# A change to a kernel

A Trainium2 kernel in raw Bass. Each change is traced through the code before it is run; then its result is given, and at the end why.

## The inputs

From the reference program:

~~~python
D_MODEL = 1024
BATCH = 1
SEQ = 256
DEPTH = 2
ATT_HEADS = 8
ATT_QK_DIM = 64
ATT_V_DIM = 2 * ATT_QK_DIM
ATT_QK_WIDTH = ATT_HEADS * 2 * ATT_QK_DIM
ATT_WIDTH = ATT_HEADS * ATT_V_DIM
ROPE_THETA = 10000.0
Q_BLOCK = 128
CONV_WIDTH = 1024
CONV_KERNEL = 31
DN_HEADS = 8
DN_HEAD_DIM = 128
DN_WIDTH = DN_HEADS * DN_HEAD_DIM
DN_SHORT_CONV = 4
DN_CHUNK = 64
N_BRANCHES = 3
RMS_EPS = 1e-6
LN_EPS = 1e-5
IN_WIDTHS = (ATT_QK_WIDTH, ATT_QK_WIDTH, ATT_WIDTH, ATT_WIDTH,
             2 * CONV_WIDTH, CONV_WIDTH,
             DN_WIDTH, DN_WIDTH, DN_WIDTH, DN_WIDTH, DN_HEADS, DN_HEADS,
             N_BRANCHES * D_MODEL)
IN_DIM = sum(IN_WIDTHS)
_first_inputs = first_inputs
_narrow_inputs = first_inputs
CTX_LEN = 256
GRID_W = 64
N_HEADS = 8
N_KV_HEADS = 2
KV_GROUP = N_HEADS // N_KV_HEADS
HEAD_DIM = 128
ATTN_WIDTH = N_HEADS * HEAD_DIM
KV_WIDTH = N_KV_HEADS * HEAD_DIM
ROPE_AXIS_DIM = HEAD_DIM // 2
HYENA_WIDTH = D_MODEL // 2
HYENA_PROJ = 3 * HYENA_WIDTH
def setup_inputs(seed=0):
    out = dict(first_inputs(seed))
    for name, value in second_inputs(seed + 1).items():
        if name != "x":
            out[name + "_2"] = value
    return out
def setup_inputs(seed=0):
    import zlib
    import numpy as np
    out = dict(_drawn_inputs(seed))
    spreads = {}
    factors = {'ctx_2': 5.777,
     'b_mod_2': 5.959,
     'norm_mix_2': 3.162,
     'q_norm_2': 8.0,
     'k_norm_2': 8.0,
     'conv_b_2': 8.0,
     'filt_b1_2': 3.381,
     'filt_b2_2': 4.342,
     'filt_freq_2': 6.013,
     'norm_ffn_2': 2.822}
    for name, (base, spread) in spreads.items():
        noise = np.random.default_rng([zlib.crc32(name.encode()), seed]).standard_normal(out[name].shape)
        drawn = base * np.exp(spread * noise) if base else spread * noise
        out[name] = jnp.asarray(drawn.astype(out[name].dtype))
    for name, factor in factors.items():
        out[name] = (out[name] * factor).astype(out[name].dtype)
    return out
~~~

## The kernel

This version passes the check below. Parts that the changes do not touch are left out, as marked.

~~~python
import math
import numpy as np
import concourse.bass as bass
from concourse import mybir
from contextlib import ExitStack
P = 128
D = 1024
KD = D // P
T = 256
NT = T // P
DEPTH = 2
HEADS = 8
QK_DIM = 64
CONV_K = 31
SHORT_K = 4
HY = 512
KH = HY // P
HY_TAPS = 3
D_FF = 2816
KF = D_FF // P
N_MOD = 6
# ... lines 22 to 29 stand in the diff
def constants():
    f = np.float64
# ... lines 32 to 52 left out
    rot2 = np.zeros((P, P))
# ... lines 54 to 58 left out
    half = P // 2
# ... lines 60 to 66 left out
    tt = np.linspace(0.0, 1.0, T)[:, None]
# ... lines 68 to 90 left out
    for name, v in (("lam_init", [0.8 - 0.6 * math.exp(-0.3 * l) for l in range(DEPTH)]),):
        c[name] = np.tile(np.array(v)[None], (P, 1))
# ... lines 93 to 100 stand in the diff
           "dn_conv_w": DEPTH * 24 * SHORT_K, "dn_a_log": DEPTH * HEADS, "dn_dt_bias": DEPTH * HEADS,
           "dn_norm_w": DEPTH, "final_norm_w": KD, "lam_qk": DEPTH * 4 * QK_DIM, "w_ba": DEPTH * KD * 16,
           "c": KD * 2, "b_mod": DEPTH * N_MOD * KD, "norm_mix": DEPTH * KD, "q_norm": DEPTH, "k_norm": DEPTH,
# ... lines 104 to 106 left out
def starts(widths):
    at, out = 0, {}
    for k, n in widths.items():
        out[k] = at
# ... lines 111 to 116 stand in the diff
LAG = 2
ATT_STEPS = 2 * HEADS
# ... lines 119 to 149 left out
def chunk_order():
    out = []
    for l in range(DEPTH):
# ... lines 153 to 159 stand in the diff
        add("cz", EARLY_CZ // 2, EARLY_CZ)
        out += sum(att_fill(l), []) + mods(l, "att") + whole(sum(delta_fill(l), []))
        add("dz", 0, 8)
# ... lines 163 to 165 left out
    for l in range(DEPTH):
        add = lambda name, a, b: out.extend((name, l, i) for i in range(a, b))
# ... lines 168 to 179 left out
ORDER = chunk_order()
MOD_TURNS = [("modt", l, i) for l in range(DEPTH) for i in range(MODS)]
CHUNK = {x: j for j, x in enumerate(ORDER)}
TAKEN = [x for x in ORDER if x[0] in ("ag", "cz", "c_out", "az", "a_out", "dz", "d_out", "w_out", "oa", "oh", "w_out2", "down")
         or (x[0] == "gu" and x[2] % 2)]
# ... lines 185 to 200 stand in the diff
    AX = mybir.AxisListType
# ... lines 202 to 224 stand in the diff
        at_l = sb("at_l", 2, 2)
        lam = sb("lam", 8)
        mod = sb("mod", DEPTH, N_MOD * KD, 2)
        mod_rows = sb("mod_rows", 2, 512)
        gains = sb("gains", 2, KD, 2)
# ... lines 230 to 240 left out
        pg = ctx.enter_context(nc.psum_tensor("pg", [P, 4, 512], F32))
        ps = ctx.enter_context(nc.psum_tensor("ps", [P, 4, 512], F32))
        ps_flat = ps[:, :, :].rearrange("p a b -> p (a b)")
# ... lines 244 to 249 stand in the diff
        ident, ones, eps6, eps5 = C("ident"), C("ones"), C("eps6"), C("eps5")
        tab = C("tab1").rearrange("p (a b) -> p a b", a=2)
        assert CONST_AT["ident"] >= 4 * HY
# ... lines 253 to 257 left out
        V = cut(big, 4096, NT, D)
        U = cut(big, 6144, KD, CONV_K - 1 + T)
        DN = cut(big, 8432, 24, T)
        raw = cut(big, 14576, 4, SHORT_K - 1 + T)
        CV = X[:, :, T:2 * T]
# ... lines 263 to 281 left out
        VX = cut(big, 10240, KH, 2 * T)
        hraw = cut(big, 12288, 4, T + 2)
        VTK = cut(big, 13320, 4, HY)
        AF = cut(big, 0, KF, 2 * T)
        MG2 = [cut(big, at, KH, 2 * T)[:, m, :] for at in (4096, 8192) for m in range(KH)]
        W4 = cut(at_buf, 0, 2 * HY)
        HQ = cut(at_buf, 1024, T)
        RR = cut(at_buf, 1280, 3, T)
# ... lines 290 to 301 stand in the diff
        HN_BASE2 = [8, 11]
        ROPE2 = [16, 21]
        IT2 = [[(h, s, b) for h in range(HEADS) for s in range(n) for b in range(NT)] for n in N_SEQ]
        IT2_BASE = [0, len(IT2[0])]
        DQ_N, DK_N, ATT_N, DO_N = range(4)
# ... lines 307 to 312 left out
        early = slice(CONST_AT[EARLY[0]], CONST_AT[EARLY[1]])
        block = ctx.enter_context(nc.Block())
        @block.sync
        def _(sp):
# ... lines 317 to 323 stand in the diff
                for s in range(RING):
                    sp.wait_ge(sem("slot_free"), (r - 1) * RING + (s + 1))
                    sp.dma_start(ring[:, s, :], w_stream[bass.ds(r * RING + s, 1), :, :].rearrange("o p n -> p (o n)"))\
                        .then_inc(sem(f"weights{s}"), 16)
        @block.gpsimd
        def _(pool):
            links = [0]
            def link(ins):
                links[0] += 1
                ins.then_inc(sem("pool_link"), 1)
# ... lines 334 to 340 stand in the diff
            def conv_gate(l):
                for m in range(KD):
# ... lines 343 to 363 left out
            pool.memset(raw[:, :, 0:SHORT_K - 1], 0.0).then_inc(sem("raw_pad"), 1)
            for l in range(DEPTH):
# ... lines 366 to 368 left out
                conv_gate(l)
                for m in range(KD):
# ... lines 371 to 381 stand in the diff
                for m in range(KD):
                    merge("d_out", l, m, False)
                add_to_x("w_out", l, T)
            pool.wait_ge(sem("norm_h"), 3 * KD)
            pool.memset(hraw[:, :, 0:1], 0.0)
            pool.memset(hraw[:, :, T + 1:T + 2], 0.0).then_inc(sem("hraw_pad"), 1)
            for l in range(DEPTH):
                n = N_TOK[l]
                for m in range(KD):
                    g, y = taken("oa", l, 2 * m), taken("oa", l, 2 * m + 1)
                    drained("oa", l, 2 * m + 1)
                    pool.tensor_tensor(MG2[m][:, 0:n], take[:, g, 0:n], take[:, y, 0:n], MUL).then_inc(sem("take_used"), 2)
                for m in range(KD):
                    g, y = taken("oh", l, 2 * m), taken("oh", l, 2 * m + 1)
                    drained("oh", l, 2 * m + 1)
# ... lines 397 to 401 left out
                    pool.tensor_tensor(AF[:, i, 0:n], AF[:, i, 0:n], take[:, taken("gu", l, 2 * i + 1), 0:n], MUL)\
                        .then_inc(sem("take_used"), 1)
# ... lines 404 to 416 stand in the diff
            def drain_fill(items):
                for name, l, i in items:
                    if name == "mod":
                        k = MODS * l + i
                        if k >= 2:
                            act.wait_ge(sem("drained"), CHUNK[MOD_TURNS[k - 2]] + 1)
                        act.activation(mod_rows[0:2, i % 2, :], ready(CHUNK[name, l, i])[0:2, :], ACT.Copy).then_inc(sem("drained"), 1)
                    elif name == "modt":
                        drain(CHUNK[name, l, i], mod[:, l, 4 * i:4 * i + 4, :].rearrange("p a b -> p (a b)"), n=8)
                    elif name in ("cz", "az", "dz"):
                        to_take(name, l, i, ACT.Silu)
                    elif name == "hy2":
                        hyena_in(l, i)
                    else:
# ... lines 431 to 436 stand in the diff
                act.activation(hraw[:, s0:s0 + ns, 1:T + 1],
                               ready(CHUNK["hy2", l, j])[:, 0:n].rearrange("p (s t) -> p s t", s=ns), ACT.Copy)\
                    .then_inc(sem("drained"), 1)
            def norm_square(i, m):
# ... lines 441 to 443 left out
                if i == 3:
                    act.wait_ge(sem("norm_h"), 2 * KD + m + 1)
# ... lines 446 to 448 left out
                act.activation(H[:, m, 0:n], X[:, m, 0:n], ACT.Square).then_inc(sem("norm_sq"), 1)
# ... lines 450 to 456 left out
            def updates(i, put):
                for m in range(KD + 2):
                    if m < KD:
                        put(m)
                    if m >= 2:
# ... lines 462 to 474 stand in the diff
                    .then_inc(sem("hn_sq"), 1)
            def hn_root(i, cols, scale):
                act.wait_ge(sem("hn_ss"), i + 1)
                if i >= 1:
                    act.wait_ge(sem("hn_done"), i)
# ... lines 480 to 484 left out
            def filter_spectrum(l):
                act.wait_ge(sem("kf_ready"), l + 1)
                act.activation(KFT, ps[:, :, :], ACT.Copy).then_inc(sem("kf_done"), 1)
            def attention_exp(l, it):
# ... lines 489 to 491 left out
                for m in range(2):
                    ins = act.activation(AT_S[:, i % 2, m * T:m * T + e], AT_S[:, i % 2, m * T:m * T + e], ACT.Exp,
                                         bias=at_m[:, i % 2, m:m + 1], accum_out=at_l[:, i % 2, m:m + 1])
# ... lines 495 to 517 left out
            def delta(l, u):
# ... lines 519 to 526 left out
                for p in range(4):
                    h, c = 2 * u + p // 2, p % 2
                    ins = act.activation(DT[:, p * P:(p + 1) * P], DT[:, p * P:(p + 1) * P], ACT.Exp,
                                         bias=NGC[:, c, h:h + 1])
# ... lines 531 to 534 left out
                for s in range(1, 7):
                    fill()
                    act.wait_ge(sem("d_x"), 6 * i + s)
                    act.activation(XS, ps[:, 1, :], ACT.Copy).then_inc(sem("d_xs"), 1)
# ... lines 539 to 542 left out
                act.activation(VN[:, 0:2 * P], ps[:, 2, 2 * P:4 * P], ACT.Copy).then_inc(sem("d_vn0"), 1)
                fill()
                act.wait_ge(sem("d_s"), i + 1)
                act.activation(S1, ps[:, 3, 0:2 * P].rearrange("p (a b) -> p a b", a=2), ACT.Copy).then_inc(sem("d_s1"), 1)
                fill()
                act.wait_ge(sem("d_v1"), i + 1)
                act.activation(VN[:, 2 * P:4 * P], ps[:, 0, 0:2 * P], ACT.Copy).then_inc(sem("d_vn1"), 1)
                fill()
                act.wait_ge(sem("d_o"), i + 1)
                act.activation(DN[:, 2 * u:2 * u + 2, :], ps[:, 1, :].rearrange("p (a b) -> p a b", a=2), ACT.Copy).then_inc(sem("d_out"), 1)
            act.dma_start(cst[:, early], consts[:, early]).then_inc(sem("loaded"), 16)
            act.dma_start(prm[:, :], params).then_inc(sem("loaded"), 16)
            act.dma_start(ANGI, pos).then_inc(sem("loaded"), 16)
            for m in range(KD):
# ... lines 557 to 562 stand in the diff
            act.wait_ge(sem("ang"), 2)
# ... lines 564 to 566 left out
            for l in range(DEPTH):
                for m in range(KD):
                    to_take("ag", l, 2 * m)
# ... lines 570 to 579 stand in the diff
                for j in range(24):
# ... lines 581 to 584 left out
                    drain(CHUNK["dn", l, j], raw[:, j % 4, SHORT_K - 1:])
                    if j >= 2:
                        dn_silu(j - 2)
                    if j == 1:
                        act.wait_ge(sem("ln_ss"), l + 1)
                        act.activation(rstd[:, 0:T], ps[:, 1, 0:T], ACT.Sqrt, bias=eps5, scale=1.0 / D).then_inc(sem("ln_rms"), 1)
                    if j == 7:
                        act.wait_ge(sem("ln_normed"), l + 1)
                        for m in range(KD):
                            act.activation(CV[:, m, :], CV[:, m, :], ACT.Silu, bias=PR("conv_ln_b", l * KD + m),
                                           scale=PR("conv_ln_w", l * KD + m)).then_inc(sem("ln_silu"), 1)
# ... lines 596 to 621 left out
                act.wait_ge(sem("d_out"), 4 * (l + 1))
                if l == DEPTH - 1:
                    act.dma_start(X[:, :, T:2 * T], ctxT).then_inc(sem("ctx_loaded"), 16)
                    act.dma_start(W4[0:64, :], fw4[0]).then_inc(sem("w4_loaded"), 16)
                hn_square(DN[:, 0:8, :])
# ... lines 627 to 632 stand in the diff
                        filter_sin(0, FILTER_1.index(i) - 1)
# ... lines 634 to 639 stand in the diff
            def attention2_exp(i, s):
                n = 2 * T if s == 0 else T
                act.wait_ge(sem("a2_max"), i + 1)
                act.activation(AT_S[:, i % 2, 0:n], ps[:, i % 2, 0:n], ACT.Exp, bias=at_m[:, i % 2, 0:1],
                               scale=P ** -0.5, accum_out=at_l[:, i % 2, 0:1]).then_inc(sem("a2_exp"), 1)
            def attention2_turned(i, s):
# ... lines 646 to 648 left out
                    act.wait_ge(sem("a2_o"), i - 1)
# ... lines 650 to 655 stand in the diff
                    ins = act.activation(take[:, q % 4, s * T:(s + 1) * T], src[:, s * T:(s + 1) * T], ACT.Copy,
                                         scale=mod[:, l, which * KD + m, s:s + 1])
                ins.then_inc(sem("drained"), 1)
            for l in range(DEPTH):
# ... lines 660 to 662 left out
                for j in range(8):
                    drain(CHUNK["q2", l, j], Q2_[:, j, 0:n], n=n)
                    if l == 0 and j == 3:
                        act.wait_ge(sem("drained"), CHUNK["q2", l, j] + 1)
# ... lines 667 to 670 left out
                act.wait_ge(sem("drained"), CHUNK["q2", l, 7] + 1)
                hn_square(Q2_[:, 4:8, :] if l == 0 else Q2_[:, :, 0:T])
                for j in range(2):
                    drain(CHUNK["k2", l, j], K2_[:, j, :], n=2 * T)
# ... lines 675 to 694 left out
                act.activation(VTK[:, 0:2 * ns, :], ps[:, 0:2 * ns, :], ACT.Copy).then_inc(sem("vt_done"), 1)
                drain_fill(next(gaps))
                for s in range(ns):
                    act.wait_ge(sem("vf_ready"), 2 * l + s + 1)
                    act.activation(VFT, ps[:, :, :], ACT.Copy).then_inc(sem("vf_done"), 1)
# ... lines 700 to 702 left out
                drain_fill([("oh", l, i) for i in range(2 * KD)])
                updates(ffn_norm[l], lambda m: gated("w_out2", l, m, 2))
                modulate(ffn_norm[l], l, 1)
# ... lines 706 to 711 stand in the diff
                    if l == 0 and i in FILTER_2[1:4]:
                        filter_sin(1, FILTER_2.index(i) - 1)
# ... lines 714 to 716 left out
            act.wait_ge(sem("norm_h"), 8 * KD)
            act.dma_start(out, H[:, :, 0:T]).then_inc(sem("stored"), 16)
            act.wait_ge(sem("stored"), 16)
        @block.vector
        def _(dve):
# ... lines 722 to 726 left out
            def within_pi(dst, arg, n, tmp, shift=0.0):
# ... lines 728 to 736 left out
                link(dve.scalar_tensor_tensor(dst, tmp, -c3, dst, MUL, ADD))
                if shift:
                    link(dve.tensor_scalar(dst, dst, shift, None, ADD))
# ... lines 740 to 758 stand in the diff
                link(dve.reciprocal(hn[:, 0:a * b], hn[:, 0:a * b]))
                dve.scalar_tensor_tensor(dst, dst, gain, hn[:, 0:a * b].rearrange("p (a b) -> p a b", a=a), MUL, MUL)\
                    .then_inc(sem("hn_done"), 1)
# ... lines 762 to 771 left out
            def sconv(l, j):
                dve.wait_ge(sem("drained"), CHUNK["dn", l, j] + 1)
# ... lines 774 to 896 left out
            def rope(i, qk, cos, sin):
# ... lines 898 to 903 left out
                dve.tensor_tensor(qk, cut(at_buf, 0, 2, T), cut(at_buf, 512, 2, T), ADD).then_inc(sem("rope"), 1)
            def modulation(l):
                dve.wait_ge(sem("drained"), CHUNK["modt", l, MODS - 1] + 1)
                link(dve.tensor_tensor(mod[:, l, :, :], mod[:, l, :, :], wide(PR("b_mod", l * N_MOD * KD, N_MOD * KD), 2), ADD))
                for which, gain in ((0, "norm_mix"), (1, "norm_ffn")):
                    at = (3 * which + 1) * KD
# ... lines 910 to 912 left out
            def filters(l):
                for k in range(3):
                    dve.wait_ge(sem("f_ready"), 3 * l + k + 1)
                    link(dve.tensor_scalar(RR[0:64, 1, :], ps[0:64, 1, 0:T], PR("filt_b", 3 * l + k)[0:64],
# ... lines 917 to 925 stand in the diff
                    norm(l, "norm_w", l * KD)
# ... lines 927 to 929 left out
                dve.scalar_tensor_tensor(CV, rep(ps[:, 0, 0:T], KD), -1.0 / D, CV, MUL, ADD).then_inc(sem("ln_centered"), 1)
                for j in range(24):
# ... lines 932 to 934 left out
                    if j == 1:
# ... lines 936 to 938 left out
                        dve.tensor_tensor(CV, CV, rep(rstd[:, 0:T], KD), MUL).then_inc(sem("ln_normed"), 1)
# ... lines 940 to 974 left out
            def hyena_conv(l, j):
# ... lines 976 to 978 left out
                dst = (X0, X1, VX)[j // 4][:, j % 4, 0:n].rearrange("p (s t) -> p s t", s=ns)
# ... lines 980 to 989 left out
            for l in range(DEPTH):
# ... lines 991 to 1015 left out
                for s in range(ns):
# ... lines 1017 to 1027 left out
                    dve.tensor_tensor(YFT[0:1, 2, :], VFT[0:1, 2, :], KFT[0:1, 2, :], MUL).then_inc(sem("y_done"), 1)
# ... lines 1029 to 1035 left out
                if l == 0:
                    dve.wait_ge(sem("norm_h"), KD * (ffn_norm[0] + 1))
                    modulation(1)
                    filters(1)
# ... lines 1040 to 1056 stand in the diff
            def chunk_halves(name, l, i, k, rhs, n, arrived=None):
                j = CHUNK[name, l, i]
                assert j == at["chunk"], (name, l, i)
                at["chunk"] += 1
                if j >= 4:
                    pe.wait_ge(sem("drained"), j - 3)
                for c in range(k):
# ... lines 1064 to 1075 stand in the diff
                ins.then_inc(sem("chunk_ready"), 1)
            def turn_rows(l, i):
                j = CHUNK["modt", l, i]
                assert j == at["chunk"]
                at["chunk"] += 1
                pe.wait_ge(sem("drained"), max(CHUNK["mod", l, i] + 1, j - 3))
                for q in range(4):
                    ins = pe.transpose(pg[:, j % 4, 2 * q:2 * q + 2], mod_rows[0:2, i % 2, q * P:(q + 1) * P], ident[0:2, 0:2])
                ins.then_inc(sem("chunk_ready"), 1)
            def normed(i):
                def wait(c):
                    pe.wait_ge(sem("norm_h"), KD * i + c + 1)
                return wait
            def joined(name, l, step):
                def wait(c):
                    pe.wait_ge(sem("take_used"), TAKE[name, l, step * c + 1] + 1)
# ... lines 1092 to 1105 left out
            def halves_of(name, l, i):
# ... lines 1107 to 1117 left out
                k, src = {"oa": (KD, Q2_), "oh": (KH, X0)}[name] if i % 2 else (KD, H)
                return chunk_halves(name, l, i, k, rows_of(src, N_TOK[l]), N_TOK[l])
            def filter_step(l, step):
                if step < 3:
                    if step == 0:
                        lhsT, rhs = PR("filt_w1", l * 64, 64)[0:33], C("zT")[0:33]
                        if l == 0:
                            pe.wait_ge(sem("hn_rms"), HN_BASE1(1) + DO_N + 1)
                        else:
                            pe.wait_ge(sem("norm_rms"), ffn_norm[0] + 1)
                    else:
                        lhsT, rhs = PR(f"filt_w{step + 1}", l * 64, 64)[0:64], HQ[0:64, :]
                        pe.wait_ge(sem("f_sin"), 3 * l + step)
                    pe.matmul(ps[0:64, 1, 0:T], lhsT, rhs, start=True, stop=True).then_inc(sem("f_ready"), 1)
                elif step == 3:
                    pe.wait_ge(sem("f_sin"), 3 * l + 3)
                    pe.wait_ge(sem("w4_loaded"), 16 * (l + 1))
                    for half in range(2):
                        for tt in range(NT):
                            ins = pe.matmul(ps[:, 2 * half + tt, :], HQ[0:64, tt * P:(tt + 1) * P],
                                            W4[0:64, half * HY:(half + 1) * HY], start=True, stop=True)
                    ins.then_inc(sem("h4_ready"), 1)
                else:
# ... lines 1141 to 1148 stand in the diff
            def norm(i):
                n = N_NORM[i]
# ... lines 1151 to 1161 left out
            def rot(i, table, qk):
                if i >= 2:
                    pe.wait_ge(sem("rope"), i - 1)
                pe.matmul(ps[:, 2 + i % 2, :], table, qk, start=True, stop=True).then_inc(sem("rot"), 1)
            def tokens_first(name, l, i, w, tt, n, freed=0):
                j = CHUNK[name, l, i]
                assert j == at["chunk"]
                at["chunk"] += 1
# ... lines 1170 to 1178 stand in the diff
                i = 2 * HEADS * l + it
                h, b = it // 2, it % 2
# ... lines 1181 to 1206 left out
            def delta_gates(l):
                pe.wait_ge(sem("hn_rms"), HN_BASE1(l) + DK_N + 1)
# ... lines 1209 to 1216 stand in the diff
                for c in range(NT):
                    ins = pe.matmul(ps[:, 1, c * HEADS:(c + 1) * HEADS], C("until"), G[:, c, :], start=True, stop=True)
# ... lines 1219 to 1221 left out
            def delta(l, u):
# ... lines 1223 to 1229 left out
                if u == 0:
                    pe.wait_ge(sem("hn_rms"), HN_BASE1(l) + ATT_N + 1)
                else:
                    pe.wait_ge(sem("d_out"), i)
# ... lines 1234 to 1301 left out
            for l in range(DEPTH):
                hx = rows_of(H, T)
                for i in range(16):
# ... lines 1305 to 1315 stand in the diff
                ins.then_inc(sem("ln_mean"), 1)
                pe.wait_ge(sem("drained"), CHUNK["qk", l, 15] + 1)
# ... lines 1318 to 1320 left out
                for i in range(24):
# ... lines 1322 to 1326 left out
                    if i == 20:
                        pe.wait_ge(sem("hn_rms"), HN_BASE1(l) + DQ_N + 1)
                        head_norm(HN_BASE1(l) + DK_N, 2048)
                    chunk("dn", l, i, KD, hx, T)
                    if i == 1:
                        pe.wait_ge(sem("ln_sq"), l + 1)
# ... lines 1333 to 1386 left out
            for l in range(DEPTH):
# ... lines 1388 to 1395 left out
                chunk("k2", l, 0, KD, rows_of(H, 2 * T), 2 * T)
                if l == 0:
# ... lines 1398 to 1406 stand in the diff
                for j in range(EARLY_HY):
                    fill([("hy2", l, j)])
                    for jj in ROPES_AFTER[j]:
                        if jj == 0:
                            pe.wait_ge(sem("hn_done"), i + 2)
# ... lines 1412 to 1466 left out
def lay_out(inp):
# ... lines 1468 to 1470 left out
    w1, w2 = [tiles_of(w) for w in a["w_in"]], [tiles_of(w) for w in a["w_in_2"]]
# ... lines 1472 to 1479 left out
    def chunk_tiles(name, l, i):
# ... lines 1481 to 1483 left out
        if name in single1:
            return w1[l](single1[name] + i * P)
# ... lines 1486 to 1492 stand in the diff
            return []
        if name == "v2":
# ... lines 1495 to 1503 left out
    at = 0
    for name, l, i in ORDER:
        own = chunk_tiles(name, l, i)
# ... lines 1507 to 1511 left out
    def put(name, at, cols):
        cols = np.asarray(cols)
# ... lines 1514 to 1547 left out
    cst = np.zeros((P, N_CONST), np.float32)
# ... lines 1549 to 1561 left out
def kernel(**inputs):
# ... lines 1563 to 1566 left out
    args = [nc.dram_tensor(f"in_{n}_dram", v.shape, mybir.dt.from_np(v.dtype), kind="ExternalInput").ap()
            for n, v in arrays.items()]
    args.append(nc.dram_tensor("out_0_dram", (P, KD, T), mybir.dt.float32, kind="ExternalOutput").ap())
# ... lines 1570 to 1573 left out
~~~

## The check

Each version is built for the chip and then run in the instruction-level simulator with its race detector on. The run must end, and the outputs must be finite and agree with the reference within bounds. A version can fail by a data race, a semaphore race, a deadlock, NaN or inf, wrong values, a read of memory that it has not written, or a refusal by the build. The simulator fills memory that was never written with NaN and refuses most reads of bytes that still belong to an earlier tile. The race detector takes semaphore waits and drains, with what follows from them, as order. Queue order serves between TensorE's matmuls and transposes, except in the row-tile case below; on another engine it does not order a compute instruction's write after an earlier compute instruction's read, whatever the distance. It also counts as data races, when nothing orders them, two engines on one PSUM bank and 32-partition quadrant, reads included; two matmuls from different row tiles of one tiling mode into one bank and quadrant; and two Pool instructions in which different Q7 cores both read or both write the same 16 partitions, the cores being counted from each operand's start partition. A wait on an engine's compute instruction covers its earlier compute instructions. Most reads of SBUF or PSUM bytes last written under another tensor's name are refused, padding included.

## Change 1, to the kernel above

~~~diff
--- before.py
+++ after.py
@@ -22,8 +22,11 @@
 N_FFT = 2 * T
 NEG = -1.0e30
 TWO_PI = 2.0 * math.pi
-TILES = 32
-RING = 3
+TILES = 16
+RING = 4
+HIGHS = 32
+PIECE = 8
+LEAD = 16
 AQ, AK, AV, AZ, GLU, CZ, DQ, DK, DV, DZ, DB, GATE = (
     0, 1024, 2048, 3072, 4096, 6144, 7168, 8192, 9216, 10240, 11264, 11280)
 Q2, K2, V2, HY2, G2 = 0, 1024, 1280, 1536, 3072
@@ -93,8 +96,8 @@
     return c
 CONST_W = {"until": P, "later": P, "causal1": T, "levels": 7 * P, "rot1": P, "tab1": 2 * T,
            "ident": P, "ones": P, "eps6": 1, "eps5": 1, "half_pi": 1, "lam_init": DEPTH, "inv1": 1,
-           "rot2": P, "cos2": T, "sin2": T, "zT": T, "decay": NT * HY,
-           "dft_fwd": NT * N_FFT, "dft_bwd": NT * N_FFT, "idft": 4 * T}
+           "rot2": P, "cos2": T, "sin2": T, "zT": T, "dft_fwd": NT * N_FFT, "idft": 4 * T,
+           "decay": NT * HY, "dft_bwd": NT * N_FFT}
 EARLY = ("ident", "rot2")
 PARAM_W = {"norm_w": DEPTH * KD, "attn_subln_w": DEPTH, "conv_dw_w": DEPTH * KD * CONV_K,
            "conv_dw_b": DEPTH * KD, "conv_ln_w": DEPTH * KD, "conv_ln_b": DEPTH * KD,
@@ -111,6 +114,7 @@
         at += n
     return out, at
 CONST_AT, N_CONST = starts(CONST_W)
+N_KEPT = CONST_AT["decay"]
 PARAM_AT, N_PARAM = starts(PARAM_W)
 def spread(items, points):
     return [items[len(items) * k // points:len(items) * (k + 1) // points] for k in range(points)]
@@ -153,7 +157,7 @@
         add = lambda name, a, b: out.extend((name, l, i) for i in range(a, b))
         add("ag", 0, 16)
         add("qk", 0, 16)
-        add("v", 0, 4)
+        add("v", 0, 8)
         add("dn", 0, 24)
         add("cz", 0, EARLY_CZ // 2)
         out += mods(l, "gates")
@@ -185,16 +189,49 @@
 TAKE = {x: q for q, x in enumerate(TAKEN)}
 def n_tiles(name, i):
     if name == "v":
-        return 4 * KD if i % 2 == 0 else 0
+        return 2 * KD if i % 2 == 0 else 0
     if name == "v2":
         return 2 * KD if i == 0 else 0
     if name == "oh" and i % 2:
         return KH
     return {"down": KF, "mod": 4 * KD, "modt": 0}.get(name, KD)
+def is_split(name, i):
+    if name in ("c_out", "a_out", "d_out", "oa", "oh"):
+        return i % 2 == 0
+    return name not in ("mod", "modt", "w_out", "w_out2", "down")
+def piece_table():
+    ends, readers, pieces, stream = [], [], [], []
+    t = s = 0
+    for j, (name, l, i) in enumerate(ORDER):
+        n = n_tiles(name, i)
+        last = j + {"v": 1, "v2": 3}.get(name, 0)
+        stream += [last] * n
+        if is_split(name, i):
+            a = 0
+            while a < n:
+                m = min(PIECE, n - a, TILES - (t + a) % TILES, HIGHS - (s + a) % HIGHS)
+                end = s + a + m - HIGHS
+                pieces.append((t + a, m, (s + a) % HIGHS, readers[end - 1] if end > 0 else None, s + a, j))
+                a += m
+            readers += [last] * n
+            s += n
+        t += n
+        ends.append(s)
+    out, j = [], 0
+    for t, m, place, reader, at, own in pieces:
+        before = (t // TILES - RING + 1) * TILES
+        while at >= ends[j] + LEAD or (reader is not None and reader >= j) or (before > 0 and stream[before - 1] > j - 2):
+            j += 1
+        assert j <= own
+        out.append((t, m, place, reader, j))
+    return out
+PIECES = piece_table()
+PIECE_OF = {t: p for p, (t, m, place, reader, j) in enumerate(PIECES)}
 N_TILES = sum(n_tiles(name, i) for name, l, i in ORDER)
 N_LOADS = -(-N_TILES // (TILES * RING)) * RING
 def build(nc, w_stream, params, fw4, pos, xT, ctxT, consts, out):
     F32 = mybir.dt.float32
+    F32R = mybir.dt.float32r
     I32 = mybir.dt.int32
     ALU = mybir.AluOpType
     ACT = mybir.ActivationFunctionType
@@ -202,23 +239,31 @@
     MUL, ADD, SUB, MAX = ALU.mult, ALU.add, ALU.subtract, ALU.max
     ctx = ExitStack()
     with ctx:
+        START = {}
         def sb(name, *shape, dt=F32):
+            START[name] = -(-nc.sbuf_base // 32) * 32
             return ctx.enter_context(nc.sbuf_tensor(name, [P, *shape], dt))
         made = {}
         def sem(name):
             if name not in made:
                 made[name] = ctx.enter_context(nc.semaphore(name))
             return made[name]
+        def typed(name, other, *shape):
+            return nc.alloc_sbuf_tensor_at(name, [P, *shape], F32R, offset=other)
         ring = sb("ring", RING, TILES * P)
-        cst = sb("cst", N_CONST)
+        ring_lo = typed("ring_lo", START["ring"], RING, TILES * P)
+        ring_hi = sb("ring_hi", HIGHS * P, dt=F32R)
+        cst = sb("cst", N_KEPT)
         prm = sb("prm", N_PARAM)
         X = sb("X", KD, 2 * T)
         H = sb("H", KD, 2 * T)
+        HL = typed("HL", START["H"], KD, 2 * T)
+        HH = sb("HH", KD, 2 * T, dt=F32R)
         rstd = sb("rstd", 2 * T)
         take = sb("take", 4, 2 * T)
-        sq = sb("sq", 2048)
         hn = sb("hn", 2048)
         at_buf = sb("at_buf", 3072)
+        sq = at_buf[:, 1024:3072]
         big = sb("big", 15616)
         ba = sb("ba", 9, 2 * HEADS)
         at_m = sb("at_m", 2, 2)
@@ -244,6 +289,7 @@
         def C(name, at=0, n=None):
             a = CONST_AT[name] + at
             return cst[:, a:a + (n or CONST_W[name])]
+        DECAY, DFT_BWD = hn[:, 0:NT * HY], hn[:, NT * HY:NT * (HY + N_FFT)]
         def PR(name, at=0, n=1):
             a = PARAM_AT[name] + at
             return prm[:, a:a + n]
@@ -290,12 +336,13 @@
         KFT = cut(cst, 0, 4, HY)
         PROD = cut(at_buf, 0, 2, HY)
         VFT = hn[:, :].rearrange("p (a b) -> p a b", a=4)
-        YFT = sq[:, :].rearrange("p (a b) -> p a b", a=4)
+        YFT = sq.rearrange("p (a b) -> p a b", a=4)
         ANGI = cut(at_buf, 0, T).bitcast(I32)
         POSF = cut(at_buf, 256, T)
         N_TOK = [2 * T, T]
         N_SEQ = [2, 1]
         N_NORM = [T, T, T, 2 * T, 2 * T, 2 * T, T, T]
+        SPLIT_NORMS = [0, 1, 3, 4, 5, 6]
         mix_norm = [3, 5]
         ffn_norm = [4, 6]
         HN_BASE1 = lambda l: 4 * l
@@ -317,7 +364,7 @@
             sp.dma_start(X[:, :, 0:T], xT).then_inc(sem("x_loaded"), 16)
             for s in range(RING):
                 sp.dma_start(ring[:, s, :], w_stream[s]).then_inc(sem(f"weights{s}"), 16)
-            first, after = slice(0, CONST_AT["tab1"]), slice(early.stop, N_CONST)
+            first, after = slice(0, CONST_AT["tab1"]), slice(early.stop, N_KEPT)
             sp.dma_start(cst[:, first], consts[:, first]).then_inc(sem("tables"), 16)
             sp.dma_start(cst[:, after], consts[:, after]).then_inc(sem("tables"), 16)
             with sp.Fori(1, N_LOADS // RING) as r:
@@ -334,7 +381,18 @@
                 pool.wait_ge(sem("pool_link"), links[0])
             def taken(name, l, i):
                 return TAKE[name, l, i] % 4
+            split = [0]
+            def ahead(j):
+                while split[0] < len(PIECES) and PIECES[split[0]][4] <= j:
+                    t, n, place, reader, step = PIECES[split[0]]
+                    split[0] += 1
+                    cols = slice(t % TILES * P, (t % TILES + n) * P)
+                    slot = t // TILES % RING
+                    pool.wait_ge(sem("high_ready"), split[0])
+                    pool.tensor_tensor(ring_lo[:, slot, cols], ring[:, slot, cols],
+                                       ring_hi[:, place * P:(place + n) * P].bitcast(F32), SUB).then_inc(sem("low_ready"), 1)
             def drained(name, l, i):
+                ahead(CHUNK[name, l, i])
                 pool.wait_ge(sem("drained"), CHUNK[name, l, i] + 1)
             def zero_conv_pad():
                 pool.memset(U[:, :, 0:CONV_K - 1], 0.0).then_inc(sem("conv_pad"), 1)
@@ -371,11 +429,13 @@
                     times_z("cz", l, m, CV)
                 for m in range(KD):
                     merge("c_out", l, m, True)
+                ahead(CHUNK["az", l, 2])
                 pool.wait_ge(sem("hn_done"), HN_BASE1(l) + ATT_N + 1)
                 for m in range(KD):
                     times_z("az", l, m, QK)
                 for m in range(KD):
                     merge("a_out", l, m, False)
+                ahead(CHUNK["dz", l, 3])
                 pool.wait_ge(sem("hn_done"), HN_BASE1(l) + DO_N + 1)
                 for m in range(KD):
                     times_z("dz", l, m, DN)
@@ -404,13 +464,27 @@
                 add_to_x("down", l, n)
         @block.scalar
         def _(act):
+            split = [0]
+            def ahead(j):
+                while split[0] < len(PIECES) and PIECES[split[0]][4] <= j:
+                    t, n, place, reader, step = PIECES[split[0]]
+                    split[0] += 1
+                    cols = slice(t % TILES * P, (t % TILES + n) * P)
+                    slot = t // TILES % RING
+                    act.wait_ge(sem(f"weights{slot}"), 16 * (t // TILES // RING + 1))
+                    if reader is not None:
+                        act.wait_ge(sem("chunk_ready"), reader + 1)
+                    act.activation(ring_hi[:, place * P:(place + n) * P], ring[:, slot, cols], ACT.Copy)\
+                        .then_inc(sem("high_ready"), 1)
             def ready(j):
+                ahead(j)
                 act.wait_ge(sem("chunk_ready"), j + 1)
                 return pg[:, j % 4, :]
             def drain(j, dst, func=ACT.Copy, n=T):
                 act.activation(dst, ready(j)[:, 0:n], func).then_inc(sem("drained"), 1)
             def to_take(name, l, i, func=ACT.Copy, n=T):
                 q = TAKE[name, l, i]
+                ahead(CHUNK[name, l, i])
                 if q >= 4:
                     act.wait_ge(sem("take_used"), q - 3)
                 drain(CHUNK[name, l, i], take[:, q % 4, 0:n], func, n)
@@ -431,6 +505,7 @@
                         to_take(name, l, i, ACT.Copy if i % 2 else ACT.Sigmoid, N_TOK[l] if name in ("oa", "oh") else T)
             def hyena_in(l, j):
                 n, ns = N_TOK[l], N_SEQ[l]
+                ahead(CHUNK["hy2", l, j])
                 if 12 * l + j >= 2:
                     act.wait_ge(sem("hconv"), 12 * l + j - 1)
                 s0 = (j % 2) * 2
@@ -462,13 +537,20 @@
                         norm_square(i, m - 2)
                 norm_root(i)
             def modulate(i, l, which):
+                n = N_NORM[i]
                 act.wait_ge(sem("mod_done"), l + 1)
-                for k in range(KD):
-                    act.wait_ge(sem("normed"), KD * (i - 3) + k + 1)
-                    for s in range(N_NORM[i] // T):
-                        ins = act.activation(H[:, k, s * T:(s + 1) * T], H[:, k, s * T:(s + 1) * T], ACT.Identity,
-                                             bias=mod[:, l, 3 * which * KD + k, s:s + 1], scale=gains[:, which, k, s:s + 1])
-                    ins.then_inc(sem("norm_h"), 1)
+                for k in range(KD + 1):
+                    if k < KD:
+                        act.wait_ge(sem("normed"), KD * (i - 3) + k + 1)
+                        for s in range(n // T):
+                            ins = act.activation(H[:, k, s * T:(s + 1) * T], H[:, k, s * T:(s + 1) * T], ACT.Identity,
+                                                 bias=mod[:, l, 3 * which * KD + k, s:s + 1], scale=gains[:, which, k, s:s + 1])
+                        ins.then_inc(sem("h_whole"), 1)
+                    if k:
+                        high_part(i, k - 1)
+            def high_part(i, k):
+                act.wait_ge(sem("h_whole"), KD * SPLIT_NORMS.index(i) + k + 1)
+                act.activation(HH[:, k, 0:N_NORM[i]], H[:, k, 0:N_NORM[i]], ACT.Copy).then_inc(sem("h_high"), 1)
             def hn_square(src):
                 a, b = src.shape[1], src.shape[2]
                 act.activation(sq[:, 0:a * b].rearrange("p (a b) -> p a b", a=a), src, ACT.Square)\
@@ -557,6 +639,9 @@
                 norm_square(0, m)
             act.wait_ge(sem("loaded"), 48)
             norm_root(0)
+            ahead(0)
+            for k in range(KD):
+                high_part(0, k)
             act.activation(sc[:, :, :], PR("c", 0, 2 * KD), ACT.Silu).then_inc(sem("silu_c"), 1)
             act.wait_ge(sem("ang"), 1)
             act.activation(tab[:, 1, :], POSF, ACT.Sin)
@@ -570,10 +655,10 @@
                     to_take("ag", l, 2 * m + 1, ACT.Sigmoid)
                 for j in range(16):
                     drain(CHUNK["qk", l, j], QK[:, j, :])
-                for j in range(4):
-                    drain(CHUNK["v", l, j], V[:, j % 2, (j // 2) * 512:(j // 2 + 1) * 512], n=512)
+                for j in range(8):
+                    drain(CHUNK["v", l, j], V[:, j % 2, (j // 2) * T:(j // 2 + 1) * T])
                 act.wait_ge(sem("ln_centered"), l + 1)
-                act.activation(sq[:, :].rearrange("p (a b) -> p a b", a=KD), CV, ACT.Square).then_inc(sem("ln_sq"), 1)
+                act.activation(sq.rearrange("p (a b) -> p a b", a=KD), CV, ACT.Square).then_inc(sem("ln_sq"), 1)
                 def dn_silu(j):
                     act.wait_ge(sem("sconv"), 24 * l + j + 1)
                     act.activation(DN[:, j, :], DN[:, j, :], ACT.Silu).then_inc(sem("dn_silu"), 1)
@@ -627,6 +712,9 @@
                 drain_fill([("dz", l, m) for m in range(2)])
                 hn_root(HN_BASE1(l) + DO_N, 2048, 1.0 / P)
                 drain_fill([("dz", l, m) for m in range(2, KD)])
+                if l == DEPTH - 1:
+                    act.wait_ge(sem("hn_done"), HN_BASE1(l) + DO_N + 1)
+                    act.dma_start(hn[:, :], consts[:, N_KEPT:]).then_inc(sem("filter_tables"), 16)
                 for i in range(2 * KD):
                     drain_fill([("d_out", l, i)])
                     if l == DEPTH - 1 and i in FILTER_1[1:4]:
@@ -634,6 +722,9 @@
                     if l == DEPTH - 1 and i == 14:
                         filter_spectrum(0)
                 updates(l + 1, lambda m: to_take("w_out", l, m))
+                if l == 0:
+                    for k in range(KD):
+                        high_part(1, k)
             for m in range(KD):
                 norm_square(3, m)
             norm_root(3)
@@ -650,6 +741,7 @@
                 act.activation(AT_T[:, i % 2, 0:n], ps[:, 2, 0:n], ACT.Copy).then_inc(sem("a2_turned"), 1)
             def gated(name, l, m, which):
                 q = TAKE[name, l, m]
+                ahead(CHUNK[name, l, m])
                 act.wait_ge(sem("take_used"), q - 3)
                 src = ready(CHUNK[name, l, m])
                 for s in range(N_SEQ[l]):
@@ -706,6 +798,7 @@
                 if l == 0:
                     act.wait_ge(sem("hyena"), N_SEQ[0])
                     act.dma_start(W4[0:64, :], fw4[1]).then_inc(sem("w4_loaded"), 16)
+                    act.dma_start(hn[:, :], consts[:, N_KEPT:]).then_inc(sem("filter_tables"), 16)
                 for i in range(KF):
                     drain(CHUNK["gu", l, 2 * i], AF[:, i, 0:n], ACT.Silu, n)
                     to_take("gu", l, 2 * i + 1, n=n)
@@ -740,19 +833,26 @@
                 lim = 3.1415925
                 return dve.tensor_scalar(dst, dst, lim, -lim, ALU.min, MAX)
             def norm(i, gain, at, dst=None):
-                dst = H if dst is None else dst
                 n = N_NORM[i]
                 dve.wait_ge(sem("norm_rms"), i + 1)
                 link(dve.reciprocal(rstd[:, 0:n], rstd[:, 0:n]))
                 for k in range(KD):
-                    dve.scalar_tensor_tensor(dst[:, k, 0:n], X[:, k, 0:n], PR(gain, at + k), rstd[:, 0:n], MUL, MUL)\
-                        .then_inc(sem("norm_h"), 1)
+                    dve.scalar_tensor_tensor((H if dst is None else dst)[:, k, 0:n], X[:, k, 0:n], PR(gain, at + k),
+                                             rstd[:, 0:n], MUL, MUL).then_inc(sem("h_whole" if i in SPLIT_NORMS else "norm_h"), 1)
+                if i in SPLIT_NORMS:
+                    low_part(i)
+            def low_part(i):
+                n = N_NORM[i]
+                for k in range(KD):
+                    dve.wait_ge(sem("h_high"), KD * SPLIT_NORMS.index(i) + k + 1)
+                    dve.tensor_tensor(HL[:, k, 0:n], H[:, k, 0:n], HH[:, k, 0:n].bitcast(F32), SUB).then_inc(sem("norm_h"), 1)
             def norm_over(i):
                 n = N_NORM[i]
                 dve.wait_ge(sem("norm_rms"), i + 1)
                 link(dve.reciprocal(rstd[:, 0:n], rstd[:, 0:n]))
                 for k in range(KD):
                     dve.tensor_tensor(H[:, k, 0:n], X[:, k, 0:n], rstd[:, 0:n], MUL).then_inc(sem("normed"), 1)
+                low_part(i)
             def head_norm(i, dst, gain):
                 a, b = dst.shape[1], dst.shape[2]
                 dve.wait_ge(sem("hn_rms"), i + 1)
@@ -917,9 +1017,10 @@
                                            PR("filt_freq", 3 * l + k)[0:64], ADD, MUL))
                     within_pi(RR[0:64, 0, :], RR[0:64, 1, :], T, RR[0:64, 2, :]).then_inc(sem("f_arg"), 1)
                 dve.wait_ge(sem("h4_ready"), l + 1)
+                dve.wait_ge(sem("filter_tables"), 16 * (l + 1))
                 for half in range(2):
                     ins = dve.tensor_tensor(VTK[:, 2 * half:2 * half + 2, :], ps[:, 2 * half:2 * half + 2, :],
-                                            C("decay").rearrange("p (a b) -> p a b", a=NT), MUL)
+                                            DECAY.rearrange("p (a b) -> p a b", a=NT), MUL)
                 ins.then_inc(sem("h4_done"), 1)
             for l in range(DEPTH):
                 if l:
@@ -1040,17 +1141,29 @@
             norm(7, "norm_final", 0)
         @block.tensor
         def _(pe):
-            at = {"tile": 0, "free": 0, "chunk": 0}
-            def tile(n=1):
+            at = {"tile": 0, "free": 0, "chunk": 0, "split": 0, "raw": False}
+            def tile(n=1, split=False):
                 t = at["tile"]
                 at["tile"] += n
                 load, off = divmod(t, TILES)
-                if off == 0:
+                if not split and (off == 0 or not at["raw"]):
                     pe.wait_ge(sem(f"weights{load % RING}"), 16 * (load // RING + 1))
                 assert off + n <= TILES
+                if t in PIECE_OF:
+                    pe.wait_ge(sem("low_ready"), PIECE_OF[t] + 1)
                 if off + n == TILES:
                     at["free"] += 1
-                return ring[:, load % RING, off * P:(off + n) * P]
+                at["raw"] = not split
+                cols = slice(off * P, (off + n) * P)
+                if not split:
+                    return ring[:, load % RING, cols]
+                place = at["split"] % HIGHS
+                at["split"] += n
+                return ring_hi[:, place * P:(place + n) * P], ring_lo[:, load % RING, cols]
+            def parts(out, a, b, start, stop):
+                first = pe.matmul(out, a[0], b[0], start=start, stop=False)
+                pe.matmul(out, a[1], b[0], start=False, stop=False)
+                return first, pe.matmul(out, a[0], b[1], start=False, stop=stop)
             def chunk(name, l, i, k, rhs, n, arrived=None):
                 for half in chunk_halves(name, l, i, k, rhs, n, arrived):
                     pass
@@ -1064,12 +1177,15 @@
                     freed = at["free"]
                     if arrived:
                         arrived(c)
-                    if name == "mod":
+                    first = None
+                    if is_split(name, i):
+                        first, ins = parts(pg[:, j % 4, 0:n], tile(split=True), (HH[:, c, 0:n], HL[:, c, 0:n]), c == 0, c == k - 1)
+                    elif name == "mod":
                         ins = pe.matmul(pg[0:2, j % 4, :], sc[:, c, :], tile(4), start=c == 0, stop=c == k - 1)
                     else:
                         ins = pe.matmul(pg[:, j % 4, 0:n], tile(), rhs(c), start=c == 0, stop=c == k - 1)
-                    if freed and c < k - 1:
-                        ins.then_inc(sem("slot_free"), freed)
+                    if freed and (first or c < k - 1):
+                        (first or ins).then_inc(sem("slot_free"), freed)
                         at["free"] -= freed
                     if c == k // 2 - 1:
                         yield
@@ -1141,8 +1257,8 @@
                     pe.wait_ge(sem("h4_done"), l + 1)
                     for ft in range(4):
                         for q in range(4):
-                            table = "dft_fwd" if q < 2 else "dft_bwd"
-                            ins = pe.matmul(ps[:, ft, :], C(table, (q % 2) * N_FFT + ft * P, P), VTK[:, q, :], start=q == 0, stop=q == 3)
+                            table = C("dft_fwd") if q < 2 else DFT_BWD
+                            ins = pe.matmul(ps[:, ft, :], table[:, (q % 2) * N_FFT + ft * P:(q % 2) * N_FFT + (ft + 1) * P], VTK[:, q, :], start=q == 0, stop=q == 3)
                     ins.then_inc(sem("kf_ready"), 1)
             def rows_of(buf, n):
                 return lambda c: buf[:, c, 0:n]
@@ -1170,9 +1286,10 @@
                 if j >= 4:
                     pe.wait_ge(sem("drained"), j - 3)
                 for k in range(KD):
-                    ins = pe.matmul(pg[:, j % 4, 0:n], H[:, k, tt * P:(tt + 1) * P], w[k], start=k == 0, stop=k == KD - 1)
+                    t = slice(tt * P, (tt + 1) * P)
+                    first, ins = parts(pg[:, j % 4, 0:n], (HH[:, k, t], HL[:, k, t]), w[k], k == 0, k == KD - 1)
                     if freed and k == 0:
-                        ins.then_inc(sem("slot_free"), freed)
+                        first.then_inc(sem("slot_free"), freed)
                         at["free"] -= freed
                 ins.then_inc(sem("chunk_ready"), 1)
             def attention_scores(l, it):
@@ -1209,8 +1326,9 @@
                 for c in range(NT):
                     for k in range(KD):
                         a = (l * KD + k) * 16
-                        ins = pe.matmul(ps[:, 0, c * 16:(c + 1) * 16], H[:, k, c * P:(c + 1) * P], PR("w_ba", a, 16),
-                                        start=k == 0, stop=k == KD - 1)
+                        for part, src in enumerate((HH, HL)):
+                            ins = pe.matmul(ps[:, 0, c * 16:(c + 1) * 16], src[:, k, c * P:(c + 1) * P].bitcast(F32), PR("w_ba", a, 16),
+                                            start=k + part == 0, stop=k + part == KD)
                 ins.then_inc(sem("ba_ready"), 1)
                 fill([("cz", l, m) for m in range(EARLY_CZ // 2)] + mods(l, "gates"))
                 pe.wait_ge(sem("g_done"), l + 1)
@@ -1305,11 +1423,11 @@
                     chunk("ag", l, i, KD, hx, T, normed(l) if i == 0 else None)
                 for i in range(16):
                     chunk("qk", l, i, KD, hx, T)
-                for half in range(2):
+                for part in range(4):
                     freed = at["free"]
-                    w = [tile(4) for k in range(KD)]
+                    w = [tile(2, split=True) for k in range(KD)]
                     for tt in range(NT):
-                        tokens_first("v", l, 2 * half + tt, w, tt, 512, freed if tt == 0 else 0)
+                        tokens_first("v", l, 2 * part + tt, w, tt, T, freed if tt == 0 else 0)
                 pe.wait_ge(sem("conv_done"), KD * (l + 1))
                 for m in range(KD):
                     ins = pe.matmul(ps[:, 0, 0:T], ones, CV[:, m, :], start=m == 0, stop=m == KD - 1)
@@ -1398,9 +1516,10 @@
                     pe.wait_ge(sem("hn_rms"), i)
                 head_norm(i, 2048)
                 chunk("k2", l, 1, KD, rows_of(H, 2 * T), 2 * T)
-                w = [tile(2) for k in range(KD)]
+                freed = at["free"]
+                w = [tile(2, split=True) for k in range(KD)]
                 for tt in range(4):
-                    tokens_first("v2", l, tt, w, tt, 2 * P)
+                    tokens_first("v2", l, tt, w, tt, 2 * P, freed if tt == 0 else 0)
                     if tt == 1:
                         pe.wait_ge(sem("hn_rms"), i + 1)
                         head_norm(i + 1, 1024)
@@ -1486,7 +1605,7 @@
         if name in single2:
             return w2[l](single2[name] + i * P)
         if name == "v":
-            return [] if i % 2 else [t for k in zip(*(w1[l](AV + m * 512 + j * P) for j in range(4))) for t in k]
+            return [] if i % 2 else [t for k in zip(*(w1[l](AV + m * 2 * P + j * P) for j in range(2))) for t in k]
         if name == "mod":
             return [t for k in zip(*(rest[name, l](i * 512 + j * P) for j in range(4))) for t in k]
         if name == "modt":
~~~

### Trace

**Step 1. Inventory.**
- Constants: `TILES` 32→16, `RING` 3→4; new `HIGHS`, `PIECE`, `LEAD`; `decay` and `dft_bwd` move to the end of `CONST_W`, `N_KEPT` cuts them from `cst`.
- Order: `v` has 8 chunks of 256 columns; `is_split` and `piece_table` plan the splitting.
- Buffers: `ring_lo` over `ring`, `HL` over `H`, new `ring_hi` and `HH`, all F32R; `sq` becomes `at_buf[:, 1024:3072]`; `DECAY`/`DFT_BWD` live in `hn`.
- SP: the table DMA stops at `N_KEPT`.
- Pool: `ahead` writes `ring_lo`, on `high_ready`/`low_ready`; explicit calls before two `hn_done` waits.
- ACT: `ahead` writes `ring_hi`; `high_part` writes `HH`; two DMAs fill `hn` under `filter_tables`.
- DVE: `low_part` writes `HL` and now raises `norm_h`; `h_whole`, `h_high` are new; `filters` waits for the tables.
- PE: `tile(split=True)`, `parts`, `slot_free` on the first matmul, gates from `HH`+`HL`, `v`/`v2` loops. Host: `v` tile order.

**Step 2. Space.** The ring goes from 3·32·128 = 12288 columns to 8192, and `ring_hi` adds 4096. `cst` loses 1024+1024 and `sq` 2048; `HH` adds 8·512 = 4096. Net growth is zero. `consts[:, N_KEPT:]` is 2048 columns, exactly `hn`.

**Step 3. Names.** Does anything read bytes under the wrong name? A raw tile returns `ring`, whose bytes only the DMA wrote. A split tile returns `ring_lo`, written by Pool. `H` bytes end as `HL`; the later readers in print, `parts` and the gates, use `HL`. `norm_square` writes `H` again before the sums are taken. The odd `oa`/`oh` chunks read `Q2_`/`X0`, not `H`. Norms 2 and 7 are not split; the final store reads `H` written as `H`. `typed` depends on `START` rounding `sbuf_base` as the allocator does; the printed lines do not show that.

**Step 4. Operand rules.** ACT rounds into F32R, and Pool and DVE subtract the `bitcast(F32)` view and write F32R. All are SBUF operands, so Pool touches no PSUM. Each `parts` matmul takes two F32R operands; the gates bitcast both halves to F32 against `w_ba`. The sum is hi·hi + lo·hi + hi·lo, so only lo·lo is lost. `start` is set on the first of the three only; the gates use `k + part == 0` and stop at 7+1 = 8 = KD, correct.

**Step 5. Norm chain.** For norm 0, DVE raises `h_whole` 8 times; `high_part(0, k)` waits k+1, raises `h_high`; `low_part` waits k+1, raises `norm_h`. Norm 1 needs 8+k+1 and follows `updates(1)` on ACT. Norm 2 raises `norm_h` directly, giving 24. Norm 3 has split index 2, so its waits start at 17, consistent with `h_whole` at 16. The end is 64 = 8·KD.

Could DVE block in `low_part` while ACT waits for `mod_done`? `modulation(1)` stands before the next turn of the layer loop, so norm 5 is safe. The place of `modulation(0)` is left out. Norm 4 uses the same `l`, already modulated.

Does `HH` get overwritten under PE? Before norm 1, ACT drained `w_out`, a chunk after every split read; a completed later PE chunk covers them. Norms 4 and 6 follow `w_out2`, norm 5 follows `down`. Closed.

**Step 6. Tile counters.** `tile(2, split=True)` needs pairs within a piece: all counts are even, pieces are 8 or smaller even cuts. High places advance by 8 per chunk, 16 for `v` and `v2`. `tile(4)` for `mod` needs offsets divisible by 4; chunk counts are 8, 16, 32 and, for odd `oh`, 4. `down` adds 176 per layer, a multiple of 16. The asserts hold.

**Step 7. High-ring reuse.** A piece at s = 32 has `end` = 8, so its reader is chunk 0. ACT waits `chunk_ready` ≥ 1, at a step with reader < j. All three matmuls precede that increment. For `v`, `last` is j+1, and for `v2` j+3, so shared weights are held until the last token block. The overwrite is ordered.

**Step 8. Slot reuse and deadlock.** A slot's last tile raises `slot_free` on the next chunk's `first`. With `stream[before-1] <= j-2`, that next chunk is normally j−1, already drained by ACT. What if j−1 is `modt`, which raises nothing? Then chunk j's first matmul raises it. The only pieces that matmul needs come earlier in the list, so PE reaches it while ACT waits. No cycle. The raise on `first` covers the previous matmuls, and Pool's and ACT's ring reads are behind `low_ready`. At the tail, SP needs `N_LOADS` − 4 frees, which full earlier loads supply.

**Step 9. Pool progress.** Pool has no work between `ag` and `cz`, but PE needs `qk`, `v`, `dn` pieces. `drained("cz", l, 0)` calls `ahead` first, covering them all in order. The body of `times_z` is left out; a wait ahead of `drained` there would matter. Before the `hn_done` waits, `ahead(az 2)` and `ahead(dz 3)` run. For `dz`, ACT drains 0 and 1, then issues `hn_root`; pieces through 3 are ready, so the root does not depend on blocked Pool work. For `az`, ACT's matching position is left out. Take slots: four deep, and `ahead` precedes the `take_used` wait on ACT, so Pool's `high_ready` wait is not behind its own release.

**Step 10. `sq` inside `at_buf`.** `rope` uses columns 0–1023 and `W4`, `PROD` also; these miss `sq`. `HQ` and `RR` start at 1024 and 1280, inside it. Filter step 0 for layer 0 waits `hn_rms` of DO, so PE has summed `sq` before DVE writes `RR`. For layer 1 it waits `norm_rms` of the FFN norm, after `YFT`. Delta's first unit on PE waits `hn_rms` of ATT. The DO square follows `d_out`. The exact columns of `AT_S` and others are left out, but their phases have data-dependent waits between them.

**Step 11. Tables in `hn`.** The first DMA waits `hn_done` of DO, the last reader. DVE waits `filter_tables` 16 before `DECAY`; PE reads `DFT_BWD` after `h4_done`, which follows that wait. ACT passes `kf_ready` in `filter_spectrum(0)` before it next writes `hn`. The second DMA waits `hyena` ≥ 2, past the `VFT` products, and DVE waits 32. No wait runs in a circle: ACT issues it before the `gu` drains.

**Step 12. `v`.** Part p fills columns 256p for tt 0 and 1: chunk j goes to `V[:, j % 2, (j // 2) * T:...]`, and the host zips two tiles from `m * 2 * P` with m = i//2 presumably, as the printed `m * 512` had. A reader waiting only on old chunk 3 would be early, but attention lines are left out and follow the `dn` drains.

**Step 13. Weighing.** No printed line yields a failure. The riskiest new access is DVE and ACT writing `sq` within `at_buf`, closed for filters by the wait on `hn_rms` at `DO_N + 1`. Next comes Pool's lead, closed by `ahead` in `drained` and the two explicit calls. Remaining doubt lies in left-out `at_buf` users and a possible deadlock near `az`. The forecast is a pass.

Verdict before the run: it passes the check (chance of passing: 69 in 100).

### Result

The version failed with a semaphore race.

~~~text
SemaphoreRace: The program ends on core 0 but no engine of the core is ordered after these semaphore increments. Wait for each on core 0 before the program ends (a plain Pool drain also waits for Pool's own DMAs):
  semaphore $103 weights2: SP (I-99) (incremented it to 1280)
  semaphore $104 weights3: SP (I-109) (incremented it to 1280)
~~~

## Trying a fix

The message says that the last increments of `weights2` and `weights3`, both to 1280, are followed by no wait. SP issues `N_LOADS` loads, rounded up to whole turns of `RING`. The chunk widths sum to 2544 tiles a layer, 5088 in all. The old 32 · 3 = 96 tiles a turn divided this into exactly 53 turns. With `TILES = 16` and `RING = 4`, 5088 tiles are 318 loads, but 80 turns issue 320, and 80 · 16 = 1280. Loads 318 and 319, in slots 2 and 3, are padding: neither `tile` nor ACT's `ahead` names them. The final increments of `weights2` and `weights3` therefore have no waiter. Waits on SP after its loop supply this for any remainder and leave the `Fori` bounds and the size of `w_stream` alone.

~~~diff
--- before.py
+++ after.py
@@ -373,4 +373,6 @@
                     sp.dma_start(ring[:, s, :], w_stream[bass.ds(r * RING + s, 1), :, :].rearrange("o p n -> p (o n)"))\
                         .then_inc(sem(f"weights{s}"), 16)
+            for s in range(RING):
+                sp.wait_ge(sem(f"weights{s}"), 16 * (N_LOADS // RING))
         @block.gpsimd
         def _(pool):
~~~

Each slot receives one initial load and 79 from the loop, so all four waits for 1280 can be met and cover every load, the two padding ones included. The loop's last `slot_free` wait asks for 316, and PE raises 317 before its last tile, so no deadlock follows. Space and data are unchanged. The message names only these two semaphores; the remaining risk is a value error that it hid. Chance of passing: 88 in 100.

The patched version passed the check.

The pass confirms that the two padding loads lacked only a waiter. Their data is still moved into the ring and still unread, but SP now ends after it has landed. The waits on `weights0` and `weights1` repeat order that PE's last tiles already bring, and cost no part of the change. The count of 5088 tiles rests partly on lines of `chunk_order` that are left out. The message agrees with it: 1280 means 320 loads, and only the last loads of slots 2 and 3 are named, so exactly two loads are padding. The patched version was not run on a chip.

## Why change 1 failed

The rule comes from the check's message: before the program ends, some engine must be ordered after every DMA's semaphore increment. What protected these lines before was divisibility alone. The passing kernel used the same rounding formula, but its loads came out as whole turns, so PE's waits for real tiles covered each slot's last load too.

Nothing reads the padding, so this run's values are not at risk. Whether a late increment disturbs a later run on a chip was not tested. The Trainium skill's page "DMA: Bandwidth & Descriptors" asks that a semaphore be 0 at first DMA use.

The trace in hindsight. Step 8 stopped short: "At the tail, SP needs `N_LOADS` − 4 frees, which full earlier loads supply." That is true, but it asks only whether SP can issue the loads, not who waits for their completion. Step 1 recorded the new `TILES` and `RING`, yet no step computed `N_TILES` or compared its full loads with the rounded count. Step 6 had the chunk sizes in hand and checked only divisibility by 2, 4 and 16, not by a whole turn of 64.

The SP block, printed to its end, closed with an increment and no wait, and the printed waits on `weights`, in `tile` and in ACT's `ahead`, follow real tiles. So step 13's "No printed line yields a failure" is false: the check listed semaphore races, but the step weighed only data hazards and a deadlock.

Step 12 rested its tile order on "presumably", which is not a check. Step 8's "A slot's last tile raises `slot_free` on the next chunk's `first`" is too broad, harmlessly: `freed = at["free"]` is read for every `c`, so a slot that ends inside a chunk, as in `mod` or `down`, is freed on that chunk's next matmul.

To carry over. When a change alters the number of tiles, the tile count per load or the ring depth of a prefetch whose load count is rounded up, recount the padding loads at the tail and find a wait for each one's last semaphore increment.
